# A change to a kernel

A Trainium2 kernel in Tile. Each change is traced through the code before it is run; then its result is given, and at the end why.

## The inputs

From the reference program:

~~~python
D_MODEL = 1024
BATCH = 1
SEQ = 1024
DEPTH = 1
DEC_BATCH = 1
DEC_SEQ = 512
PAST_LEN = 128
MIX_WIDTH = D_MODEL
MLA_HEADS = 8
QK_NOPE = 64
QK_ROPE = 32
V_HEAD = 64
MLA_WIDTH = MLA_HEADS * V_HEAD
Q_LORA = 256
KV_LORA = 256
FNET_GROUPS = 4
FNET_WIDTH = MIX_WIDTH - MLA_WIDTH
FNET_GROUP_DIM = FNET_WIDTH // FNET_GROUPS
IN_COLS = Q_LORA + KV_LORA + QK_ROPE + FNET_WIDTH
D_FF = 2816
CONV_W = 3
ROPE_THETA = 10000.0
RMS_EPS = 1e-6
Q_BLOCK = 128
ATTN_SCALE = 1.0 / math.sqrt(QK_NOPE + QK_ROPE)
kernel_name = "hybrid_mla_fnet_convffn_encoder"
_drawn_inputs = setup_inputs
def setup_inputs(seed: int = 0) -> dict:
    key = jax.random.key(seed)
    ks = jax.random.split(key, 20)
    f32 = jnp.float32
    def nrm(k, shape, fan_in):
        return jax.random.normal(k, shape, f32) * (fan_in ** -0.5)
    def gain(k, dim):
        return 1.0 + 0.02 * jax.random.normal(k, (DEPTH, dim), f32)
    return {
        "x_prompt": jax.random.normal(ks[0], (BATCH, SEQ, D_MODEL), f32),
        "x_sample": jax.random.normal(ks[1], (DEC_BATCH, DEC_SEQ, D_MODEL), f32),
        "g_pre_mix": gain(ks[2], D_MODEL),
        "w_in": nrm(ks[3], (DEPTH, D_MODEL, IN_COLS), D_MODEL),
        "g_q": gain(ks[4], Q_LORA),
        "w_uq": nrm(ks[5], (DEPTH, Q_LORA, MLA_HEADS * (QK_NOPE + QK_ROPE)), Q_LORA),
        "g_kv": gain(ks[6], KV_LORA),
        "w_ukv": nrm(ks[7], (DEPTH, KV_LORA, MLA_HEADS * (QK_NOPE + V_HEAD)), KV_LORA),
        "w_fnet": nrm(ks[8], (DEPTH, FNET_GROUPS, FNET_GROUP_DIM, FNET_GROUP_DIM), FNET_GROUP_DIM),
        "w_out": nrm(ks[9], (DEPTH, MIX_WIDTH, D_MODEL), MIX_WIDTH),
        "g_post_mix": gain(ks[10], D_MODEL),
        "g_pre_ffn": gain(ks[11], D_MODEL),
        "w_gate": nrm(ks[12], (DEPTH, D_MODEL, D_FF), D_MODEL),
        "w_up": nrm(ks[13], (DEPTH, D_MODEL, D_FF), D_MODEL),
        "conv_w": nrm(ks[14], (DEPTH, CONV_W, D_FF), CONV_W),
        "conv_b": 0.01 * jax.random.normal(ks[15], (DEPTH, D_FF), f32),
        "w_down": nrm(ks[16], (DEPTH, D_FF, D_MODEL), D_FF),
        "g_post_ffn": gain(ks[17], D_MODEL),
    }
def setup_inputs(seed=0):
    import zlib
    import numpy as np
    out = dict(_drawn_inputs(seed))
    spreads = {}
    factors = {'g_pre_mix': 3.33,
     'g_q': 8.0,
     'g_kv': 8.0,
     'g_post_mix': 3.536,
     'g_pre_ffn': 3.388,
     'conv_b': 22.834,
     'g_post_ffn': 17.762}
    for name, (base, spread) in spreads.items():
        noise = np.random.default_rng([zlib.crc32(name.encode()), seed]).standard_normal(out[name].shape)
        drawn = base * np.exp(spread * noise) if base else spread * noise
        out[name] = __import__('jax').numpy.asarray(drawn.astype(out[name].dtype))
    for name, factor in factors.items():
        out[name] = (out[name] * factor).astype(out[name].dtype)
    return out
~~~

## The kernel

This version passes the check below. Parts that the changes do not touch are left out, as marked.

~~~python
import math
from contextlib import ExitStack
import concourse.bass as bass
import concourse.tile as tile
from concourse import mybir
from concourse.masks import make_identity
from concourse._compat import with_exitstack
F32 = mybir.dt.float32
F32R = mybir.dt.float32r
AF = mybir.ActivationFunctionType
ALU = mybir.AluOpType
AX = mybir.AxisListType
PSUM = bass.MemoryType.PSUM
DRAM = bass.MemoryType.DRAM
P = 128
D = 1024
KT = D // P
S_LONG = 1024
S_SHORT = 512
HEADS = 8
NOPE = 64
ROPE = 32
LORA = 256
GROUPS = 4
D_FF = 2816
NJ = D_FF // P
EPS = 1e-6
ORDER = (7, 0, 1, 2, 3, 4, 5, 6)
ATTN_SCALE = 1.0 / math.sqrt(NOPE + ROPE)
NPG = 51
# ... lines 31 to 35 left out
def kernel_body(
    ctx: ExitStack,
    tc: tile.TileContext,
    x_prompt, x_sample, g_pre_mix, w_in, g_q, w_uq, g_kv, w_ukv, w_fnet, w_out,
    g_post_mix, g_pre_ffn, w_gate, w_up, conv_w, conv_b, w_down, g_post_ffn,
    t_rope, t_sel, t_dft, t_dft_l, t_dft_s,
    y_prompt, y_sample,
):
    nc = tc.nc
    w_in, w_uq, w_ukv, w_fnet, w_out = w_in[0], w_uq[0], w_ukv[0], w_fnet[0], w_out[0]
    w_gate, w_up, conv_w, w_down = w_gate[0], w_up[0], conv_w[0], w_down[0]
    sb = ctx.enter_context(tc.tile_pool(name="sb", bufs=1))
    psp = ctx.enter_context(tc.tile_pool(name="psp", bufs=1, space=PSUM))
    dr = ctx.enter_context(tc.tile_pool(name="dr", bufs=1, space=DRAM))
    uid = [0]
    def nm(base):
        uid[0] += 1
        return f"{base}_{uid[0]}"
    def pg(shape, dt, base):
        return sb.tile(shape, dt, tag="pg", bufs=NPG, name=nm(base))
    def small(base, n=1, bufs=8):
        return sb.tile([P, n], F32, tag=f"sm_{base}", bufs=bufs, name=nm(base))
    def ps1(base):
        return psp.tile([P, 512], F32, tag="ps", bufs=4, name=nm(base))
    def ps2(base):
        return psp.tile([P, 1024], F32, tag="ps2", bufs=2, name=nm(base))
    def f32(ap):
        return ap.bitcast(F32)
    mm = nc.tensor.matmul
    def load(dst, src):
        nc.sync.dma_start(dst, src)
    def store(dst, src):
        nc.sync.dma_start(dst, src)
    pending = [[], []]
    def store_later(dst, src):
        pending[1].append((dst, src))
    def flush(keep=0):
        pending[0] += pending[1][:0 if keep else len(pending[1])]
        for dst, src in pending[0]:
            store(dst, src)
        pending[:] = [pending[1] if keep else [], []]
    def split(hi, lo, src, lo_eng=None):
        nc.scalar.copy(hi, src)
        (lo_eng or nc.gpsimd).tensor_tensor(out=lo, in0=src, in1=f32(hi), op=ALU.subtract)
    ident = sb.tile([P, P], F32, name="ident")
    make_identity(nc, ident)
    sel = sb.tile([P, P], F32, name="sel")
    mhalf = sb.tile([P, 2], F32, name="mhalf")
    nc.vector.memset(mhalf, -0.5)
    mone = sb.tile([P, 1], F32, name="mone")
    nc.vector.memset(mone, -1.0)
    par = sb.tile([P, P], F32, name="par")
    first_row = {}
    def load_params(col, entries):
        rows = pg([P, P], F32, "parr")
        row = 0
        for keys, ap, n in entries:
            load(rows[row:row + n, :], ap.rearrange("(k p) -> k p", p=P))
            step = n // len(keys)
            for i, key in enumerate(keys):
                first_row[key] = col + row + i * step
            row += n
        return col, row, rows
    def finish_params(col, row, rows):
        pt0 = ps1("pt0")
        nc.tensor.transpose(pt0[:, 0:row], rows[0:row, :], ident[0:row, 0:row])
        nc.vector.tensor_copy(par[:, col:col + row], pt0[:, 0:row])
    def param(key, i):
        c = first_row[key] + i
        return par[:, c:c + 1]
    def rstd(ss, n, cols=1):
        v = small("v", cols)
        nc.vector.tensor_scalar(out=v, in0=ss, scalar1=1.0 / n, scalar2=EPS, op0=ALU.mult, op1=ALU.add)
        r = small("r", cols)
        nc.gpsimd.tensor_tensor(out=r, in0=v, in1=mhalf[:, 0:cols], op=ALU.pow)
        return r
    def transposed_split(blocks, col, gcol, base):
        pt = ps1(base)
        for b in range(4):
            nc.tensor.transpose(pt[:, b * P:(b + 1) * P], blocks[b][:, col:col + P], ident)
        t = pg([P, 2, 512], F32R, base)
        nc.scalar.activation(t[:, 0, :], pt, AF.Copy, scale=gcol)
        nc.vector.scalar_tensor_tensor(out=t[:, 1, :], in0=pt, scalar=gcol, in1=f32(t[:, 0, :]), op0=ALU.mult, op1=ALU.subtract)
        return t
    def seq(x, y, S, tdft, name):
# ... lines 121 to 124 left out
        q.mixT = dr.tile([D, S], F32, name=f"mixT_{name}")
        q.x1 = dr.tile([S, D], F32, name=f"x1_{name}")
# ... lines 127 to 132 left out
    def load_x(q, c, blocks=range(4)):
        xs = []
        for b in blocks:
            t0 = c * 512 + b * P
            xb = pg([P, D], F32, "xb")
            load(xb, q.x[t0:t0 + P, :])
            xs.append(xb)
        return xs
    def norm_x(xs):
        for xb in xs:
            junk = pg([P, D], F32, "junk")
            ss = small("ss")
            nc.scalar.activation(junk, xb, AF.Square, accum_out=ss)
            r = rstd(ss, D)
            nc.vector.tensor_scalar(out=xb, in0=xb, scalar1=r, scalar2=None, op0=ALU.mult)
    def prep_win(w, k, raw, eng):
        hi = pg([P, 1024], F32R, "winh")
        lo = pg([P, 1024], F32R, "winl")
        split(hi, lo, raw, eng)
        w.t.append((hi, lo))
    def load_win(k):
        raw = pg([P, 1024], F32, "winr")
        load(raw[:, 0:512], w_in[k * P:(k + 1) * P, 0:512])
        load(raw[:, 512:1024], w_in[k * P:(k + 1) * P, 544:1056])
        return raw
    def prep_win_kr(w):
        krr = pg([P, KT, 32], F32, "krr")
        load(krr, w_in[:, 512:544].rearrange("(k p) c -> p k c", p=P))
        w.kr = pg([P, KT, P], F32R, "krw")
        nc.scalar.copy(w.kr[:, :, 0:32], krr)
        nc.gpsimd.tensor_tensor(out=w.kr[:, :, 64:96], in0=krr, in1=f32(w.kr[:, :, 0:32]), op=ALU.subtract)
        for o in (0, 64):
            nc.gpsimd.tensor_copy(w.kr[:, :, o + 32:o + 48], f32(w.kr[:, :, o + 16:o + 32]))
            nc.gpsimd.tensor_copy(w.kr[:, :, o + 48:o + 64], f32(w.kr[:, :, o:o + 16]))
    def transpose_blocks(xs, k, bs, t):
        pt = ps1("hT")
        n = len(bs) * P
        for i, b in enumerate(bs):
            nc.tensor.transpose(pt[:, i * P:(i + 1) * P], xs[b][:, k * P:(k + 1) * P], ident)
        s, g = slice(bs[0] * P, bs[0] * P + n), param("pre", k)
        nc.scalar.activation(t[:, 0, s], pt[:, 0:n], AF.Copy, scale=g)
        nc.vector.scalar_tensor_tensor(out=t[:, 1, s], in0=pt[:, 0:n], scalar=g, in1=f32(t[:, 0, s]), op0=ALU.mult, op1=ALU.subtract)
    def transpose_x1(xs, k):
        return transposed_split(xs, k * P, param("pre", k), "hT")
    def in_products(w, hT, bs, outs, ks=range(KT)):
        for k in ks:
            wh, wl = w.t[k]
            for b, o in zip(bs, outs):
                s = slice(b * P, (b + 1) * P)
                for part, ww in ((0, wh), (0, wl), (1, wh)):
                    for i in range(2):
                        mm(o[i], hT[k][:, part, s], ww[:, i * 512:(i + 1) * 512],
                           start=(k == 0 and part == 0 and ww is wh), stop=(k == KT - 1 and part == 1))
    def pair_out(wide):
        if wide:
            t = ps2("pc")
            return t[:, 0:512], t[:, 512:1024]
        return ps1("pc"), ps1("pf")
    def in_finish(q, c, b, o, cb):
# ... lines 192 to 196 left out
        for i in range(2):
            hs = slice(i * LORA, (i + 1) * LORA)
            nc.scalar.activation(cn[:, hs], pc[:, hs], AF.Square, accum_out=ss[:, i:i + 1])
        r = rstd(ss, LORA, 2)
        for i in range(2):
            hs = slice(i * LORA, (i + 1) * LORA)
# ... lines 203 to 219 left out
    def key_rope(q, c, w, hT, cs4):
        pk = ps1("pk")
        for k in range(KT):
            mm(pk, w.kr[:, k, :], hT[k][:, 0, :], start=(k == 0), stop=False)
            mm(pk, w.kr[:, k, :], hT[k][:, 1, :], start=False, stop=(k == KT - 1))
        km = pg([P, 512], F32, "km")
        nc.vector.tensor_tensor(out=km, in0=pk, in1=cs4[:, c * 512:(c + 1) * 512], op=ALU.mult)
        return km
    def key_rope_finish(q, c, km):
        if q.kr is None:
            q.kr = pg([P, q.S], F32, "kr")
        pk2 = ps1("pk2")
        mm(pk2, sel, km, start=True, stop=True)
        nc.scalar.copy(q.kr[:, c * 512:(c + 1) * 512], pk2)
    def transpose_c(q, c, cb):
        for t in range(4):
            q.c[t][c] = transposed_split(cb, t * P, param("q", t) if t < 2 else param("kv", t - 2), "cT")
# ... lines 237 to 251 left out
    def fourier_load(q, n):
        raw = pg([P, 2, q.tdft.shape[3]], F32, "tr")
        load(raw, q.tdft[n])
        q.traw[n] = raw
    def fourier_table(q, n, eng=None):
        w = q.tdft.shape[3]
        if 4 * w <= 1024:
            t = pg([P, 2, 2, w], F32R, "th")
            th, tl = t[:, 0], t[:, 1]
        else:
            th = pg([P, 2, w], F32R, "th")
            tl = pg([P, 2, w], F32R, "tl")
        split(th, tl, q.traw[n], eng)
        q.tab[n] = (th, tl)
    def fourier_operand(q, key):
        eh = pg([P, 2, 512], F32R, "eh")
        el = pg([P, 2, 512], F32R, "el")
        split(eh, el, q.fold[key], nc.vector)
        q.ops[key] = (eh, el)
    def fourier_fold(q):
        a, b = q.fold["s", 0], q.fold["s", 1]
        for key, op in (("e", ALU.add), ("o", ALU.subtract)):
            t = q.fold[key] = pg([P, 2, 512], F32, "ff")
            nc.gpsimd.tensor_tensor(out=t, in0=a, in1=b, op=op)
    def fourier_positions(q, g):
        H, Q = q.S // 2, q.S // 4
        gs = slice(g * P, (g + 1) * P)
        yh = pg([P, 2, 2, Q], F32R, "yh")
        yl = pg([P, 2, 2, Q], F32R, "yl")
        py = [ps1("py"), ps1("py")]
        def products(i, cols, terms, first, last):
            o = py[i][:, cols]
            for z, (key, j, n, m, tc) in enumerate(terms):
                (eh, el), (th, tl) = q.ops[key], q.tab[n]
                a = first and z == 0
                mm(o, eh[:, j, gs], th[:, m, tc], start=a, stop=False)
                mm(o, eh[:, j, gs], tl[:, m, tc], start=False, stop=False)
                mm(o, el[:, j, gs], th[:, m, tc], start=False, stop=(last and z == len(terms) - 1))
        full = slice(0, H)
        if q.C == 1:
            for i, key in enumerate("sd"):
                products(i, full, [((key, 0), n, n, i, full) for n in range(2)], True, True)
        else:
            products(1, full, [(("d", 0), n, 0, n, full) for n in range(2)], True, False)
            for c, key in enumerate("eo"):
                cs = slice(c * Q, (c + 1) * Q)
                products(0, cs, [(key, n, 2, n, cs) for n in range(2)], True, True)
            products(1, full, [(("d", 1), n, 1, n, full) for n in range(2)], False, True)
        for i in range(2):
            src, dh, dl = py[i][:, full], yh[:, :, i, :], yl[:, :, i, :]
            if q.C == 2 and i == 0:
                src = src.rearrange("p (c t j) -> p c t j", c=2, t=2)
                dh, dl = (t.rearrange("p t (j c) -> p c t j", c=2) for t in (dh, dl))
            else:
                src = src.rearrange("p (t j) -> p t j", t=2)
            nc.scalar.copy(dh, src)
            nc.vector.tensor_tensor(out=dl, in0=src, in1=f32(dh), op=ALU.subtract)
        return yh, yl
    def fourier_channels(q, g, w, y):
        S, H, Q = q.S, q.S // 2, q.S // 4
        norm = 1.0 / math.sqrt(S * P)
        gs = slice(g * P, (g + 1) * P)
        yh, yl = y
        yh2, yl2 = (t.rearrange("p t i j -> p t (i j)") for t in y)
        def product(o, i, yhi, ylo):
            mm(o, w.hi[:, i, gs], yhi, start=True, stop=False)
            mm(o, w.hi[:, i, gs], ylo, start=False, stop=False)
            mm(o, w.lo[:, i, gs], yhi, start=False, stop=True)
        pv = ps1("pv")
        product(pv[:, 0:H], 1, yh2[:, 1, :], yl2[:, 1, :])
        pu = ps1("pu")
        product(pu[:, 0:H], 0, yh2[:, 0, :], yl2[:, 0, :])
        px = ps1("px")
        product(px[:, 0:2], 0, yh2[:, 1, 0:2], yl2[:, 1, 0:2])
        vs = pg([P, H], F32, "vs")
        nc.scalar.mul(vs, pv[:, 0:H], norm)
        nc.vector.memset(vs[:, 0:1], 0.0)
        fT = pg([P, S], F32, "fT")
        def stt(o, a, b, op):
            nc.vector.scalar_tensor_tensor(out=o, in0=a, scalar=norm, in1=b, op0=ALU.mult, op1=op)
        stt(fT[:, 0:H:2], pu[:, 0:Q], vs[:, 0:Q], ALU.subtract)
        stt(fT[:, 1:H:2], pu[:, Q:H], vs[:, Q:H], ALU.subtract)
        stt(fT[:, S - 2:H:-2], pu[:, 1:Q], vs[:, 1:Q], ALU.add)
        stt(fT[:, S - 1:H:-2], pu[:, Q:H], vs[:, Q:H], ALU.add)
        nc.scalar.mul(fT[:, H:H + 1], px[:, 0:1], norm)
        store(q.mixT[512 + g * P:512 + (g + 1) * P, :], fT)
    def fourier_steps(q, w):
        y = [None] * GROUPS
        def positions(g):
            y[g] = fourier_positions(q, g)
        def channels(g):
            fourier_channels(q, g, w, y[g])
        steps = [lambda: positions(0)]
        for g in range(GROUPS):
            if g + 1 < GROUPS:
                steps.append(lambda g=g: positions(g + 1))
            steps.append(lambda g=g: channels(g))
        return steps
    def load_attention(ws, w, cols):
        for kt in range(2):
            raw = pg([P, HEADS, cols], F32, "wqkvr")
            load(raw, w[kt * P:(kt + 1) * P, :].rearrange("p (h c) -> p h c", h=HEADS))
            ws.append(raw)
    def prep_attention_kv(w, wkv):
        w.q, w.k, w.v = [], [], []
        for kt in range(2):
            raw = wkv[kt]
            t = pg([P, 2, HEADS, 64], F32R, "wv")
            split(t[:, 0], t[:, 1], raw[:, :, 64:128], nc.vector)
            w.v.append(t.rearrange("p t h c -> p t (h c)"))
            t = pg([P, 2, HEADS, 64], F32R, "wk")
            for d0, s0, n in ((0, ORDER[0], 1), (1, 0, HEADS - 1)):
                split(t[:, 0, d0:d0 + n], t[:, 1, d0:d0 + n], raw[:, s0:s0 + n, 0:64])
            w.k.append(t.rearrange("p t h c -> p t (h c)"))
    def prep_attention_q(w, wq):
        for kt in range(2):
            raw = wq[kt]
            arr = pg([P, HEADS, P], F32, "wqa")
            for odd in range(2):
                src = raw[:, odd::2, :]
                dst = arr[:, odd::2, :]
                n0, r0 = (0, 64) if odd else (64, 0)
                nc.vector.tensor_copy(dst[:, :, n0:n0 + 64], src[:, :, 0:64])
                nc.vector.tensor_copy(dst[:, :, r0:r0 + 32], src[:, :, 64:96])
                nc.vector.tensor_copy(dst[:, :, r0 + 32:r0 + 48], src[:, :, 80:96])
                nc.vector.tensor_copy(dst[:, :, r0 + 48:r0 + 64], src[:, :, 64:80])
            hi = pg([P, HEADS, P], F32R, "wqh")
            lo = pg([P, HEADS, P], F32R, "wql")
            split(hi, lo, arr)
            w.q.append((hi, lo))
        w.cs = []
        for i in range(2):
            t = pg([P, S_LONG], F32, "cs")
            load(t, t_rope[i])
            w.cs.append(t)
    def attention_values(q, w, blocks=None):
        for b in blocks or range(q.KB):
            c, s = b // 4, slice((b % 4) * P, (b % 4 + 1) * P)
            pv = ps1("pv")
            for kt in range(2):
                ct = q.c[2 + kt][c]
                mm(pv, ct[:, 0, s], w.v[kt][:, 0, :], start=(kt == 0), stop=False)
                mm(pv, ct[:, 0, s], w.v[kt][:, 1, :], start=False, stop=False)
                mm(pv, ct[:, 1, s], w.v[kt][:, 0, :], start=False, stop=(kt == 1))
            t = pg([P, 4, 4, 64], F32R, "vc")
            src = pv.rearrange("p (a b c) -> p a b c", a=4, b=2)
            nc.scalar.copy(t[:, :, 0:4:3, :], src)
            nc.vector.tensor_tensor(out=t[:, :, 1:3, :], in0=src, in1=f32(t[:, :, 0:4:3, :]), op=ALU.subtract)
            q.vc[b] = t.rearrange("p a b c -> p a (b c)")
    def attention_keys(q):
        S, C = q.S, q.C
        for odd in range(2):
            rows = slice(64, P) if odd else slice(0, 64)
            if C == 1:
                t = pg([P, 2, S], F32R, "kt")
                hi, lo = t[:, 0, :], t[:, 1, :]
            else:
                hi, lo = pg([P, S], F32R, "kt"), pg([P, S], F32R, "kt")
            nc.scalar.copy(hi[rows, :], q.kr[rows, :])
            nc.vector.tensor_tensor(out=lo[rows, :], in0=q.kr[rows, :], in1=f32(hi[rows, :]), op=ALU.subtract)
            q.ks.append((hi, lo))
    def project_k(q, w, i):
        for c in range(q.C):
            pk = ps1("pk")
            s0 = i * P
            for kt in range(2):
                ct = q.c[2 + kt][c]
                mm(pk, w.k[kt][:, 0, s0:s0 + P], ct[:, 0, :], start=(kt == 0), stop=False)
                mm(pk, w.k[kt][:, 0, s0:s0 + P], ct[:, 1, :], start=False, stop=False)
                mm(pk, w.k[kt][:, 1, s0:s0 + P], ct[:, 0, :], start=False, stop=(kt == 1))
            cc = slice(c * 512, (c + 1) * 512)
            for odd in (1, 0):
                rows = slice(0, 64) if odd else slice(64, P)
                hi, lo = q.ks[odd]
                nc.scalar.copy(hi[rows, cc], pk[rows, :])
                nc.vector.tensor_tensor(out=lo[rows, cc], in0=pk[rows, :], in1=f32(hi[rows, cc]), op=ALU.subtract)
    def project_q(q, w, h):
        S = q.S
        if q.C == 1:
            t = pg([P, 2, S], F32R, "qh")
            hi, lo = t[:, 0, :], t[:, 1, :]
        else:
            hi, lo = pg([P, S], F32R, "qh"), pg([P, S], F32R, "ql")
        for c in range(q.C):
            pq = ps1("pq")
            for kt in range(2):
                ct = q.c[kt][c]
                wh, wl = w.q[kt]
                mm(pq, wh[:, h, :], ct[:, 0, :], start=(kt == 0), stop=False)
                mm(pq, wh[:, h, :], ct[:, 1, :], start=False, stop=False)
                mm(pq, wl[:, h, :], ct[:, 0, :], start=False, stop=(kt == 1))
            cc = slice(c * 512, (c + 1) * 512)
            t = pg([P, 512], F32, "qt")
            nc.vector.tensor_tensor(out=t, in0=pq, in1=w.cs[h % 2][:, cc], op=ALU.mult)
            split(hi[:, cc], lo[:, cc], t, nc.vector if q.C == 1 else None)
        q.qt[h] = (hi, lo)
    def scores(q, h, c, b, pr):
        S = q.S
        qh, ql = q.qt[h]
        kh, kl = q.ks[h % 2]
        s = slice(c * 512 + b * P, c * 512 + (b + 1) * P)
        sc = ps2("sc")
        halves = [slice(i * 512, (i + 1) * 512) for i in range(q.C)]
        for st, mv, a, z in ((qh, kh, True, False), (qh, kl, False, False), (ql, kh, False, True)):
            for hs in halves:
                mm(sc[:, hs], st[:, s], mv[:, hs], start=a, stop=z)
        mx = small("mx")
        sm = small("sm")
        nc.vector.tensor_reduce(out=mx, in_=sc[:, 0:S], op=ALU.max, axis=AX.X, negate=True)
        nc.scalar.activation(pr, sc[:, 0:S], AF.Exp, bias=mx, scale=1.0, accum_out=sm)
        rs = small("rs")
        nc.gpsimd.tensor_tensor(out=rs, in0=sm, in1=mone, op=ALU.pow)
        nc.gpsimd.tensor_tensor(out=pr, in0=pr, in1=rs.to_broadcast([P, S]), op=ALU.mult)
    def transpose_p(q, prs, kb):
        pt = ps1("pt")
        for b in range(4):
            nc.tensor.transpose(pt[:, b * P:(b + 1) * P], prs[b][:, kb * P:(kb + 1) * P], ident)
        t = pg([P, 2, 512], F32R, "pT")
        nc.scalar.copy(t[:, 0, :], pt)
        nc.vector.tensor_tensor(out=t[:, 1, :], in0=pt, in1=f32(t[:, 0, :]), op=ALU.subtract)
        return t
    def values(q, h, kb, t, pa):
        st = q.vc[kb][:, h // 2, (h % 2) * P:(h % 2 + 1) * P]
        mm(pa, st, t[:, 0, :], start=(kb == 0), stop=False)
        mm(pa, st, t[:, 1, :], start=False, stop=(kb == q.KB - 1))
    def attention_finish(q, h, c, pa):
        rows, other = (slice(64, P), slice(0, 64)) if h % 2 else (slice(0, 64), slice(64, P))
        t = pg([P, 512], F32, "at")
        nc.scalar.copy(t[rows, :], pa[other, :])
        nc.vector.tensor_tensor(out=t[rows, :], in0=pa[rows, :], in1=t[rows, :], op=ALU.add)
        store(q.mixT[h * 64:(h + 1) * 64, c * 512:(c + 1) * 512], t[rows, :])
    def attention(seqs, w, late, hooks):
        units = [(q, h, c) for q in seqs for h in ORDER for c in range(q.C)]
        LAG = 4
        queue = []
        prev = None
        def weigh():
            q, h, c, kb, t, pa = queue.pop(0)
            values(q, h, kb, t, pa)
            if kb == q.KB - 1:
                attention_finish(q, h, c, pa)
        for i in range(len(units) + 1):
            cur = units[i] if i < len(units) else None
            if cur is None:
                while queue:
                    weigh()
                rest = late()
# ... lines 499 to 501 left out
            for b in range(4):
                if cur is not None:
# ... lines 504 to 513 left out
                    prs.append(pr)
                    if after is not None and after[2] == 0:
                        if b == 0:
                            project_q(after[0], w, after[1])
                        if b == 3 and after[1] % 2 == 1 and after[1] != ORDER[0]:
                            project_k(after[0], w, (after[1] + 1) // 2)
                        if b == 3 and after[1] == ORDER[0]:
                            attention_keys(after[0])
                            project_k(after[0], w, 0)
                if prev is not None:
                    q, h, c, ps = prev
                    per = q.KB // 4
                    for kb in range(b * per, (b + 1) * per):
# ... lines 527 to 530 left out
                        if len(queue) > LAG:
                            weigh()
                if cur is None and b == 0:
                    rest()
            prev = (*cur, prs) if cur is not None else None
        while queue:
            weigh()
    def load_wout(k):
        raw = pg([P, D], F32, "wor")
        load(raw, w_out[k * P:(k + 1) * P, :])
        return raw
    def prep_wout(raw, eng=None):
        hi = pg([P, D], F32R, "woh")
        lo = pg([P, D], F32R, "wol")
        split(hi, lo, raw, eng)
        return hi, lo
    def broadcast_gain(g):
        t = pg([P, D], F32, "gb")
        load(t, g.to_broadcast([P, D]))
        return t
    def mix_load(q, c):
        raws = []
        for k in range(0, KT, 2):
            raw = pg([P, 2, 512], F32, "mtr")
            load(raw, q.mixT[k * P:(k + 2) * P, c * 512:(c + 1) * 512].rearrange("(k p) s -> p k s", p=P))
            raws.append(raw)
        return raws
    def mix_operands(raws):
        mt = []
        for k, raw in enumerate(raws):
            hi = pg([P, 2, 512], F32R, "mth")
            lo = pg([P, 2, 512], F32R, "mtl")
            split(hi, lo, raw, nc.vector if k % 2 else nc.gpsimd)
            mt += [(hi[:, 0], lo[:, 0]), (hi[:, 1], lo[:, 1])]
        return mt
    HALVES = (slice(0, 512), slice(512, 1024))
    def out_product(b, mt, w):
        s = slice(b * P, (b + 1) * P)
        pm = ps2("pm")
        for k in range(KT):
            ah, al = mt[k]
            wh, wl = w[k]
            for st, mv in ((ah, wh), (ah, wl), (al, wh)):
                for hs in HALVES:
                    mm(pm[:, hs], st[:, s], mv[:, hs], start=(k == 0 and st is ah and mv is wh), stop=(k == KT - 1 and st is al))
        return pm
    def out_finish(q, c, b, pm, gb):
# ... lines 578 to 582 left out
        nc.scalar.activation(m, pm, AF.Square, accum_out=ss)
        r = rstd(ss, D)
        nc.vector.scalar_tensor_tensor(out=m, in0=pm, scalar=r, in1=gb, op0=ALU.mult, op1=ALU.mult)
        nc.vector.tensor_tensor(out=xb, in0=xb, in1=m, op=ALU.add)
        store(q.x1[t0:t0 + P, :], xb)
        ss = small("ss")
        nc.scalar.activation(m, xb, AF.Square, accum_out=ss)
        r = rstd(ss, D)
        nc.vector.tensor_scalar(out=m, in0=xb, scalar1=r, scalar2=None, op0=ALU.mult)
        return m
    def out_block(q, c, b, mt, w, gb):
        return out_finish(q, c, b, out_product(b, mt, w), gb)
    def transpose_h2(q, c, hb):
        for k in range(KT):
            q.h2[k][c] = transposed_split(hb, k * P, param("ffn", k), "h2T")
    def tt(eng, o, a, b, op):
        eng.tensor_tensor(out=o, in0=a, in1=b, op=op)
    def combine_left(a11, a12, a21, a22, base, eng):
        s12, s34 = pg([P, 2, 512], F32, base), pg([P, 2, 512], F32, base)
        n = a11.shape[1]
        s = [t[:, i, 0:n] for t in (s12, s34) for i in range(2)]
        tt(eng, s[0], a21, a22, ALU.add)
        tt(eng, s[1], s[0], a11, ALU.subtract)
        tt(eng, s[2], a11, a21, ALU.subtract)
        tt(eng, s[3], a12, s[1], ALU.subtract)
        return s12, s34
    def combine_right(b11, b12, b21, b22, base, eng, eng2=None):
        t12, t34 = pg([P, 2, 512], F32, base), pg([P, 2, 512], F32, base)
        tt(eng, t12[:, 0, :], b12, b11, ALU.subtract)
        tt(eng, t12[:, 1, :], b22, t12[:, 0, :], ALU.subtract)
        tt(eng2 or eng, t34[:, 0, :], b22, b12, ALU.subtract)
        tt(eng2 or eng, t34[:, 1, :], b21, t12[:, 1, :], ALU.subtract)
        return t12, t34
    def operand(src, base, eng):
        t = pg([P, 2, 512], F32R, base)
        split(t[:, 0, :], t[:, 1, :], src, eng)
        return t
    NPAIR = NJ // 2
    A11, A12, A22, S1, S2, S3, S4 = range(7)
    left = [dr.tile([7, P, 768], F32, name=f"left_{p}") for p in range(NPAIR)]
    def load_weight(w, j):
        raw = pg([P, KT, P], F32, "wr")
        load(raw, w[:, j * P:(j + 1) * P].rearrange("(k p) c -> p k c", p=P))
        return raw
    def convolve(g, t, j, S):
        nc.scalar.activation(t, g, AF.Identity, scale=param("w1", j), bias=param("cb", j))
        nc.vector.scalar_tensor_tensor(out=t[:, 1:S], in0=g[:, 0:S - 1], scalar=param("w0", j), in1=t[:, 1:S], op0=ALU.mult, op1=ALU.add)
        nc.vector.scalar_tensor_tensor(out=t[:, 0:S - 1], in0=g[:, 1:S], scalar=param("w2", j), in1=t[:, 0:S - 1], op0=ALU.mult, op1=ALU.add)
        nc.scalar.activation(t, t, AF.Gelu_apprx_tanh)
    class ShortGateUp:
        AHEAD = 3
        def __init__(self, q):
            self.q = q
            self.order = [(kind, j) for j in range(NJ) for kind in "gu"]
            self.done = 0
            self.ready = {}
            self.pair = None
        def prepare(self, upto):
            while self.done < min(upto, len(self.order)):
                kind, j = key = self.order[self.done]
                raw = load_weight(w_gate if kind == "g" else w_up, j)
                hi = pg([P, KT, P], F32R, "wh")
                lo = pg([P, KT, P], F32R, "wl")
                split(hi, lo, raw, nc.vector if kind == "u" else nc.gpsimd)
                self.ready[key] = (hi, lo)
                self.done += 1
        def product(self, kind, j, o):
            self.prepare(self.order.index((kind, j)) + 1 + self.AHEAD)
            hi, lo = self.ready.pop((kind, j))
            for k in range(KT):
                for st, part in ((hi, 0), (hi, 1), (lo, 0)):
                    mm(o, st[:, k, :], self.q.h2[k][0][:, part, :], start=(k == 0 and st is hi and part == 0), stop=(k == KT - 1 and st is lo))
            return o
        def unit(self, j):
            S = self.q.S
# ... lines 658 to 665 left out
            if j % 2:
                p, H, ta = j // 2, S // 2, self.pair
                s = combine_left(ta[:, 0, 0:H], ta[:, 1, 0:H], ta[:, 0, H:S], ta[:, 1, H:S], "sa", nc.vector)
                o = left[p].rearrange("i p c -> p i c")[:, :, 512:768]
                store_later(o[:, A11:A12 + 1, :], ta[:, :, 0:H])
# ... lines 671 to 673 left out
    class LongGateUp:
        def __init__(self, q):
            self.q = q
            self.a = [[None] * 4 for _ in range(7)]
            self.raw, self.w = {}, {}
            self.t = None
# ... lines 680 to 696 left out
        def left_operands(self, kk, n):
            for i, src in self.parts[n]:
                self.a[i][kk] = operand(src, "hl", nc.vector if i % 2 else nc.gpsimd)
        def fetch(self, j):
            if j < NJ and j not in self.raw:
                self.raw[j] = load_weight(w_gate, j), load_weight(w_up, j)
        def weight_steps(self, j):
# ... lines 704 to 710 left out
            def step(n):
                if n == "b11":
                    box["t"] = combine_right(b11, b12, b21, b22, "wt", nc.gpsimd)
                t12, t34 = box["t"]
                src = dict(b11=b11, t2=t12[:, 1, :], b21=b21, t1=t12[:, 0, :], t3=t34[:, 0, :], t4=t34[:, 1, :], b22=b22)[n]
                w[n] = operand(src, "wx", nc.vector if n in ("t1", "b22") else nc.gpsimd)
            return [lambda n=n: step(n) for n in ("b11", "t2", "b21", "t1", "t3", "t4", "b22")]
        def product(self, o, i, w, start, stop):
            for kk in range(4):
                a, s = self.a[i][kk], slice(kk * P, (kk + 1) * P)
                for wp, ap in ((0, 0), (0, 1), (1, 0)):
                    mm(o, w[:, wp, s], a[:, ap, :], start=(start and kk == 0 and wp == 0 and ap == 0), stop=(stop and kk == 3 and wp == 1), skip_group_check=True)
        def unit(self, j, down=None):
            S = self.q.S
# ... lines 725 to 770 left out
            p, t1, t2 = j // 2, self.t, t
            s = combine_left(t1[:, 0:512], t2[:, 0:512], t1[:, 512:S], t2[:, 512:S], "sa", nc.vector)
            if down is not None:
                down.raw["aw", 0, p] = s[0][:, 0:1, :]
# ... lines 775 to 780 left out
    class Down:
        AHEAD = 9
        BLOCKS = (4, 5, 0, 1, 2, 3)
        ORDER = (
            (S1, "t1", True), (S2, "t2", True), (A22, "t4", True), (A11, (0, 0), True), (A12, (1, 0), False), (S3, "t3", True), (S4, (1, 1), True),
        )
        def __init__(self, short, long):
            self.rows = [(long, b * P, 512 + b * P) for b in range(4)] + [(short, b * P, 256 + b * P) for b in range(2)]
            self.keys = [(n, p) for n in range(7) for p in range(NPAIR)]
            self.done = self.fetched = 0
            self.raw, self.ready, self.comb = {}, {}, {}
        def fetch(self, upto):
            while self.fetched < min(upto, len(self.keys)):
                n, p = key = self.keys[self.fetched]
                i, what, _ = self.ORDER[n]
                if p % 2 == 0 and ("aw", n, p) not in self.raw:
                    self.raw["aw", n, p] = self.left(i, range(p, min(p + 2, NPAIR)), slice(0, 512), "raw")
                if p % 4 == 0:
# ... lines 799 to 812 left out
        def left(self, i, ps, cols, base):
            ra = pg([P, len(ps), cols.stop - cols.start], F32, base)
            for z, p in enumerate(ps):
                load(ra[:, z, :], left[p][i, :, cols])
            return ra
        def both(self, ra, base):
            hi, lo = (pg(list(ra.shape), F32R, base) for _ in range(2))
            split(hi, lo, ra, nc.vector)
            return hi, lo
        def right(self, n, p, what):
# ... lines 823 to 825 left out
            if what == "t3":
                tt(nc.vector, rb[:, 1, :], rb[:, 1, :], rb[:, 0, :], ALU.subtract)
                return rb[:, 1, :]
            if what == "t1" and p % 2 == 0:
                self.comb[p // 2] = pg([P, 2, 512], F32, "tc")
            t = self.comb[p // 2][:, p % 2, :]
            if what == "t1":
                tt(nc.vector, t, rb[:, 1, :], rb[:, 0, :], ALU.subtract)
            else:
                tt(nc.vector, t, rb, t, ALU.subtract)
            return t
        def prepare(self, upto):
            self.fetch(upto)
            while self.done < min(upto, len(self.keys)):
                n, p = self.keys[self.done]
                if p % 2 == 0:
                    self.wide = self.both(self.raw.pop(("aw", n, p)), "aw")
                if p % 4 == 0:
                    self.narrow = self.both(self.raw.pop(("an", n, p)), "an")
                w = operand(self.right(n, p, self.ORDER[n][1]), "bw", nc.gpsimd)
                self.ready[n, p] = ([t[:, p % 2, :] for t in self.wide], [t[:, p % 4, :] for t in self.narrow], w)
                self.done += 1
        def products(self, o, b, ops, start, stop):
            wide, narrow, w = ops
            (ah, al), s = (wide, b) if b < 4 else (narrow, b - 4)
            s = slice(s * P, (s + 1) * P)
            for st, wp in ((ah, 0), (ah, 1), (al, 0)):
                mm(o, st[:, s], w[:, wp, :], start=(start and st is ah and wp == 0), stop=(stop and st is al), skip_group_check=True)
        def banks(self):
            wide = ps2("po2")
            return [ps1("po") for _ in range(4)] + [wide[:, 0:512], wide[:, 512:1024]]
        def halves(self, base):
            t = [pg([P, 2, 512], F32, base) for _ in range(3)]
            return [t[b // 2][:, b % 2, :] for b in range(6)]
        def run(self):
            self.junk = pg([P, D], F32, "junk")
            last = 6
            blocks = self.BLOCKS
            for n in range(last):
                if self.ORDER[n][2]:
                    bk = self.banks()
                for p in range(NPAIR):
                    at = n * NPAIR + p
                    self.fetch(at + 3 + self.AHEAD)
                    self.prepare(at + 1 + min(self.AHEAD, 6 + 2 * at))
                    ops = self.ready.pop((n, p))
                    for b in range(6):
                        self.products(bk[b], b, ops, self.ORDER[n][2] and p == 0, p == NPAIR - 1)
                    flush()
                    if n == 5 and p % 2 == 0:
                        self.start_first(c11[p // 2], ss[p // 2])
                if n == 0:
                    m5 = self.halves("m5")
                    for b in range(6):
                        nc.scalar.copy(m5[b], bk[b])
                elif n == 1:
                    u1 = self.halves("u1")
                    for b in range(6):
                        nc.scalar.copy(u1[b], bk[b])
                elif n == 2:
                    m4 = self.halves("m4")
                    for b in range(6):
                        nc.scalar.copy(m4[b], bk[b])
                elif n == 3:
                    for b in range(6):
                        tt(nc.vector, u1[b], bk[b], u1[b], ALU.add)
                    for b in range(6):
                        for m in (m4, m5):
                            tt(nc.gpsimd, m[b], u1[b], m[b], ALU.add)
                elif n == 4:
                    self.gb = broadcast_gain(g_post_ffn)
                    c11, ss = self.halves("c11"), [small("ssd", 2) for _ in range(6)]
                    for b in range(6):
                        nc.scalar.copy(c11[b], bk[b])
                elif n == 5:
                    c2 = {}
                    for b in blocks:
                        c2[b] = pg([P, 2, 512], F32, "c2")
                        for i, m in enumerate((m4, m5)):
                            tt(nc.vector, c2[b][:, i, :], bk[b], m[b], ALU.add)
            self.prepare(len(self.keys))
            bk = self.banks()
            flush()
            xb = self.residual(blocks[0], 1)
            for i, b in enumerate(blocks):
                nxt = self.residual(blocks[i + 1], 1) if i < 5 else None
                for p in range(NPAIR):
                    self.products(bk[b], b, self.ready[last, p], p == 0, p == NPAIR - 1)
                    if i < 3 and p in (2, 7):
                        k = blocks[2 * i + p // 7]
                        self.finish_second(k, c2[k])
                self.finish_first(b, bk[b], m5[b], c11[b], ss[b], xb)
                xb = nxt
        def residual(self, b, i):
            q, t0 = self.rows[b][0], self.rows[b][i]
            xb = pg([P, D], F32, "x1")
            load(xb, q.x1[t0:t0 + P, :])
            return xb
        def finish_second(self, b, c):
            q, _, t0 = self.rows[b]
            c = c.rearrange("p i c -> p (i c)")
            xb = self.residual(b, 2)
            ss = small("ss")
            nc.scalar.activation(self.junk, c, AF.Square, accum_out=ss)
            tt(nc.gpsimd, c, c, self.gb, ALU.mult)
            r = rstd(ss, D)
            nc.vector.scalar_tensor_tensor(out=xb, in0=c, scalar=r, in1=xb, op0=ALU.mult, op1=ALU.add)
            store(q.y[t0:t0 + P, :], xb)
        def start_first(self, c, ss):
            nc.scalar.activation(self.junk[:, 0:512], c, AF.Square, accum_out=ss[:, 0:1])
            tt(nc.gpsimd, c, c, self.gb[:, 0:512], ALU.mult)
        def finish_first(self, b, po, u, c11, ss, xb):
            q, t0, _ = self.rows[b]
            c = pg([P, 512], F32, "c12")
            tt(nc.vector, c, po, u, ALU.add)
            nc.scalar.activation(self.junk[:, 0:512], c, AF.Square, accum_out=ss[:, 1:2])
            sa = small("ss")
            tt(nc.vector, sa, ss[:, 0:1], ss[:, 1:2], ALU.add)
            tt(nc.vector if b in self.BLOCKS[-2:] else nc.gpsimd, c, c, self.gb[:, 512:1024], ALU.mult)
            r = rstd(sa, D)
            for h, hs in ((c11, HALVES[0]), (c, HALVES[1])):
                nc.vector.scalar_tensor_tensor(out=xb[:, hs], in0=h, scalar=r, in1=xb[:, hs], op0=ALU.mult, op1=ALU.add)
                store(q.y[t0:t0 + P, hs], xb[:, hs])
    short = seq(x_sample, y_sample, S_SHORT, t_dft_s, "s")
    long = seq(x_prompt, y_prompt, S_LONG, t_dft_l, "l")
    chunks = [(short, 0), (long, 0), (long, 1)]
    win = Ctx()
    win.t = []
    xs, raws = [], []
    for b in range(4):
        xs += load_x(*chunks[0], (b,))
        if b == 0:
            pre = load_params(0, [(("pre",), g_pre_mix[0], KT)])
        raws.append(load_win(b))
    raws += [load_win(k) for k in range(4, KT)]
    hT = [pg([P, 2, 512], F32R, "hT") for _ in range(KT)]
    first = [pair_out(True), pair_out(True)]
    norm_x(xs[0:1])
    finish_params(*pre)
    prep_win(win, 0, raws[0], nc.vector)
    transpose_blocks(xs, 0, (0,), hT[0])
    norm_x(xs[1:2])
    in_products(win, hT, (0,), first[0:1], (0,))
    prep_win(win, 1, raws[1], nc.vector)
    transpose_blocks(xs, 1, (0,), hT[1])
    in_products(win, hT, (0,), first[0:1], (1,))
    prep_win(win, 2, raws[2], nc.gpsimd)
    for k in range(2):
        transpose_blocks(xs, k, (1,), hT[k])
        in_products(win, hT, (1,), first[1:2], (k,))
    for k in range(2, KT):
        transpose_blocks(xs, k, (0, 1), hT[k])
        if k + 1 < KT:
            prep_win(win, k + 1, raws[k + 1], nc.gpsimd if k % 2 else nc.vector)
        in_products(win, hT, (0, 1), first, (k,))
        if k in (2, 3):
            norm_x(xs[k:k + 1])
        if k >= 4:
            for i in (2 * k - 8, 2 * k - 7):
                transpose_blocks(xs, i, (2, 3), hT[i])
    prep_win_kr(win)
    load(sel, t_sel)
    rest = load_params(KT, [
        (("ffn",), g_pre_ffn[0], KT), (("q",), g_q[0], 2), (("kv",), g_kv[0], 2),
        (("w0", "w1", "w2"), conv_w.rearrange("i f -> (i f)"), 3 * NJ), (("cb",), conv_b[0], NJ),
    ])
    cs4 = pg([P, S_LONG], F32, "cs4")
    load(cs4, t_rope[2])
    prev = None
    fs = []
    def between0():
        wf.append(prep_fourier())
        for n in range(2):
            fourier_load(short, n)
            fourier_table(short, n, nc.vector if n % 2 else nc.gpsimd)
        for key in "sd":
            fourier_operand(short, (key, 0))
        fs.extend(fourier_steps(short, wf[0]))
    def between1():
        load_attention(wkvr, w_ukv, NOPE + 64)
        for f in fs[:3]:
            f()
    def between2():
        for f in fs[3:7]:
            f()
        for n in (0, 2):
            fourier_load(long, n)
    def between3():
        prep_attention_kv(wa, wkvr)
        fourier_fold(long)
        fs[7]()
        fourier_table(long, 0)
    wf, wkvr, wqr = [], [], []
    wa = Ctx()
    between = [between0, between1, between2, between3]
    for i, (q, c) in enumerate(chunks):
        if i + 1 < len(chunks):
            xs = load_x(*chunks[i + 1])
        cb = Blocks()
        blocks = [0, 1, 2, 3]
        if i == 0:
            for b, o in enumerate(first):
                in_finish(q, c, b, o, cb)
            blocks = [2, 3]
        for b in blocks:
            o = pair_out(not (i == 0 and b == 2))
            in_products(win, hT, (b,), (o,))
            if b == 3 and i + 1 < len(chunks):
                nxt = [transpose_x1(xs, k) for k in range(2)]
            in_finish(q, c, b, o, cb)
            if b == 0 and i == 1:
                finish_params(*rest)
            if b == 0 and prev is not None:
                key_rope_finish(prev[0], prev[1], prev[3])
                transpose_c(*prev[:3])
            if b == 2 and i + 1 < len(chunks):
                norm_x(xs)
            if i == 2:
                between[b]()
        cur = hT
        if i + 1 < len(chunks):
            hT = nxt + [transpose_x1(xs, k) for k in range(2, KT)]
        else:
            transpose_c(q, c, cb)
        km = key_rope(q, c, win, cur, cs4)
        prev = (q, c, cb, km)
    fourier_load(long, 1)
    load_attention(wqr, w_uq, NOPE + ROPE)
    fourier_operand(long, ("d", 0))
    fourier_table(long, 2)
    for key in "eo":
        fourier_operand(long, key)
    attention_values(short, wa)
    key_rope_finish(prev[0], prev[1], prev[3])
    fourier_table(long, 1)
    fourier_operand(long, ("d", 1))
    for i, f in enumerate(fourier_steps(long, wf[0])):
        f()
        if i == 1:
            prep_attention_q(wa, wqr)
            attention_keys(short)
    project_k(short, wa, 0)
    project_q(short, wa, ORDER[0])
    gb1 = broadcast_gain(g_post_mix)
    wo = []
    hooks = {}
    def at(unit, f):
        hooks.setdefault(unit, []).append(f)
    box = {}
    raws = {}
    def wload(k):
        raws[k] = load_wout(k)
    def wsplit(k):
        wo.append(prep_wout(raws[k], nc.vector if k % 2 else nc.gpsimd))
    for k, load_at, split_at in (
        (0, (5, 0, 0), (5, 1, 2)), (1, (5, 1, 0), (6, 0, 2)), (2, (6, 1, 2), (7, 0, 0)), (3, (6, 1, 2), (7, 0, 1)),
        (4, (6, 1, 3), (7, 0, 2)), (5, (7, 0, 0), (7, 0, 3)), (6, (7, 0, 1), (7, 1, 0)), (7, (7, 0, 2), (7, 1, 1)),
    ):
        at(("l", *load_at), lambda k=k: wload(k))
        at(("l", *split_at), lambda k=k: wsplit(k))
    for b in range(8):
        at(("s", b // 2, 0, b % 2 * 2), lambda b=b: attention_values(long, wa, (b,)))
    at(("l", 7, 1, 0), lambda: box.update(mr=mix_load(short, 0), mt=[]))
    at(("l", 7, 1, 3), lambda: box["mt"].extend(mix_operands(box["mr"][0:2])))
    gu_short, gu_long = ShortGateUp(short), LongGateUp(long)
    def mix_short():
        mt = box["mt"]
        mt += mix_operands(box["mr"][2:4])
        hb = box["hb"] = []
        for b in range(3):
            hb.append(out_block(short, 0, b, mt, wo, gb1))
            if b == 1:
                gu_short.prepare(2)
        return lambda: hb.append(out_block(short, 0, 3, mt, wo, gb1))
    attention((short, long), wa, mix_short, hooks)
    short.h2 = [[None] for _ in range(KT)]
    transpose_h2(short, 0, box["hb"])
    hb = ([], [])
    steps = {}
    steps[1] = [lambda: box.update(mr=mix_load(long, 0))]
    steps[2] = [lambda: box.update(mt=mix_operands(box["mr"]))]
    def blocks(c, bs):
        for b in bs:
            hb[c].append(out_block(long, c, b, box["mt"], wo, gb1))
    def last_block():
        raws = mix_load(long, 1)
        pm = out_product(3, box["mt"], wo)
        box["mt"] = mix_operands(raws)
        hb[0].append(out_finish(long, 0, 3, pm, gb1))
    steps[3] = [lambda: blocks(0, range(2))]
    steps[4] = [lambda: blocks(0, (2,)), last_block]
    steps[5] = [lambda: blocks(1, range(2))]
    steps[6] = [lambda: blocks(1, range(2, 4))]
    for kk in range(4):
        steps[8 + 3 * kk] = [lambda kk=kk: gu_long.left(kk, hb)]
        steps[9 + 3 * kk] = [lambda kk=kk: gu_long.left_operands(kk, slice(0, 4))]
        steps[10 + 3 * kk] = [lambda kk=kk: gu_long.left_operands(kk, slice(4, 7))]
    steps.setdefault(NJ - 2, []).append(lambda: gu_long.fetch(0))
    steps.setdefault(NJ - 1, []).extend([lambda: [f() for f in gu_long.weight_steps(0)], lambda: gu_long.fetch(1)])
    for j in range(NJ):
        for f in steps.get(j, ()):
            f()
        gu_short.unit(j)
    down = Down(short, long)
    for j in range(NJ):
        gu_long.unit(j, down if j == NJ - 1 else None)
    down.run()
def _tables():
    import numpy as np
    f4 = np.float32
    pos = np.arange(S_LONG, dtype=f4)
    inv = (f4(10000.0) ** (-np.arange(0, ROPE, 2, dtype=f4) / f4(ROPE))).astype(f4)
    ang = (pos[:, None] * inv[None, :]).astype(f4)
    cos, sin = np.cos(ang).T.astype(f4), np.sin(ang).T.astype(f4)
    one = np.ones((64, S_LONG), f4)
    rot = np.concatenate([cos, cos, -sin, sin])
    rope = np.stack([
        np.concatenate([rot, one]) * f4(ATTN_SCALE),
        np.concatenate([one, rot]) * f4(ATTN_SCALE),
        np.concatenate([rot, rot]),
    ]).astype(f4)
    r = np.arange(P)
    sel = (r[:, None] % 32 == r[None, :] % 32).astype(f4)
    a = 2 * np.pi * ((r[:, None] * r[None, :]) % P) / P
    dft = np.stack([np.cos(a), np.sin(a)]).astype(f4)
    out = [np.ascontiguousarray(rope), sel, dft]
    for S in (S_LONG, S_SHORT):
        H, Q = S // 2, S // 4
        n, j = np.arange(H), np.arange(Q)
        ae = 2 * np.pi * ((n[:, None] * j[None, :]) % H) / H
        ao = 2 * np.pi * ((n[:, None] * (2 * j + 1)[None, :]) % S) / S
        se = np.sin(ae)
        se[:, 0] = np.where(n % 2, -1.0, 1.0)
        odd = np.concatenate([np.cos(ao), np.sin(ao)], 1).reshape(H // P, P, H)
        if S == S_SHORT:
            even = np.concatenate([np.cos(ae), se], 1).reshape(H // P, P, H)
            t = np.stack([even, odd], 2)
        else:
            even = np.concatenate([np.cos(ae[:, 0::2]), se[:, 0::2], np.cos(ae[:, 1::2]), se[:, 1::2]], 1)[:Q].reshape(Q // P, P, H)
            t = np.concatenate([odd, even]).reshape(3, 2, P, H).transpose(0, 2, 1, 3)
        out.append(np.ascontiguousarray(t).astype(f4))
    return out
_INS = ['x_prompt', 'x_sample', 'g_pre_mix', 'w_in', 'g_q', 'w_uq', 'g_kv', 'w_ukv', 'w_fnet', 'w_out',
        'g_post_mix', 'g_pre_ffn', 'w_gate', 'w_up', 'conv_w', 'conv_b', 'w_down', 'g_post_ffn']
_TABLES = ['t_rope', 't_sel', 't_dft', 't_dft_l', 't_dft_s']
_OUTS = [((1, S_LONG, D), 'float32'), ((1, S_SHORT, D), 'float32')]
def kernel(**inputs):
    import numpy as _np
    import concourse.bacc as _bacc
    import concourse.tile as _tile
    from concourse import mybir as _mybir
    from concourse.bass_utils import run_bass_kernel_spmd as _run
    nc = _bacc.Bacc("TRN2", target_bir_lowering=False, num_devices=1)
    arrays, args = {}, []
    feeds = [(n, _np.ascontiguousarray(inputs[n])) for n in _INS] + list(zip(_TABLES, _tables()))
    for name, a in feeds:
        arrays[f"in_{name}_dram"] = a
        args.append(nc.dram_tensor(f"in_{name}_dram", a.shape, _mybir.dt.from_np(a.dtype), kind="ExternalInput").ap())
    for i, (shape, dtype) in enumerate(_OUTS):
        dt = _mybir.dt.from_np(_np.dtype(dtype))
        args.append(nc.dram_tensor(f"out_{i}_dram", shape, dt, kind="ExternalOutput").ap())
# ... lines 1187 to 1191 left out
~~~

## The check

Each version is built for the chip and then run in the instruction-level simulator with its race detector on. The run must end, and the outputs must be finite and agree with the reference within bounds. A version can fail by a data race, a semaphore race, a deadlock, NaN or inf, wrong values, a read of memory that it has not written, or a refusal by the build. The simulator fills memory that was never written with NaN and refuses most reads of bytes that still belong to an earlier tile. Tile gives a tile its slot at its first write; tiles of one tag take their slots in the order in which the code first writes them, while other ready work may be reordered; a deadlock over slots is found when the kernel is built.

## Change 1, to the kernel above

~~~diff
--- before.py
+++ after.py
@@ -380,6 +380,7 @@
             split(hi, lo, arr)
             w.q.append((hi, lo))
         w.cs = []
+    def load_rope(w):
         for i in range(2):
             t = pg([P, S_LONG], F32, "cs")
             load(t, t_rope[i])
@@ -1002,7 +1003,6 @@
             fourier_operand(short, (key, 0))
         fs.extend(fourier_steps(short, wf[0]))
     def between1():
-        load_attention(wkvr, w_ukv, NOPE + 64)
         for f in fs[:3]:
             f()
     def between2():
@@ -1011,7 +1011,6 @@
         for n in (0, 2):
             fourier_load(long, n)
     def between3():
-        prep_attention_kv(wa, wkvr)
         fourier_fold(long)
         fs[7]()
         fourier_table(long, 0)
@@ -1040,6 +1039,14 @@
                 transpose_c(*prev[:3])
             if b == 2 and i + 1 < len(chunks):
                 norm_x(xs)
+            if i == 1 and b == 0:
+                load_attention(wkvr, w_ukv, NOPE + 64)
+            if i == 1 and b == 1:
+                prep_attention_kv(wa, wkvr)
+            if i == 1 and b == 1:
+                load_attention(wqr, w_uq, NOPE + ROPE)
+            if i == 1 and b == 2:
+                prep_attention_q(wa, wqr)
             if i == 2:
                 between[b]()
         cur = hT
@@ -1050,7 +1057,6 @@
         km = key_rope(q, c, win, cur, cs4)
         prev = (q, c, cb, km)
     fourier_load(long, 1)
-    load_attention(wqr, w_uq, NOPE + ROPE)
     fourier_operand(long, ("d", 0))
     fourier_table(long, 2)
     for key in "eo":
@@ -1062,7 +1068,7 @@
     for i, f in enumerate(fourier_steps(long, wf[0])):
         f()
         if i == 1:
-            prep_attention_q(wa, wqr)
+            load_rope(wa)
             attention_keys(short)
     project_k(short, wa, 0)
     project_q(short, wa, ORDER[0])
~~~

### Trace

1. The diff, hunk by hunk.
 - `prep_attention_q` loses the two `cs` loads. A new `load_rope(w)` takes them (tag `pg`, two `[P, 1024]` F32 tiles).
 - `between1` loses `load_attention(wkvr, w_ukv, 128)`, and `between3` loses `prep_attention_kv`.
 - In the chunk loop at `i == 1`: b=0 loads `w_ukv`, b=1 splits it and loads `w_uq`, b=2 runs `prep_attention_q`. All of these are `pg` tiles.
 - After the loop, the `w_uq` load goes. At Fourier step 1, `prep_attention_q` becomes `load_rope(wa)`.

2. Names and bytes. `wf, wkvr, wqr = [], [], []` and `wa = Ctx()` stand before the loop, so the moved calls find them. `prep_attention_kv` reads `wkvr[0..1]`, appended at b=0. `prep_attention_q` reads `wqr[0..1]`, appended at b=1. `w.cs = []` is set at i=1, b=2, `load_rope` appends later, and `project_q` first reads `w.cs[h % 2]` after that. The loads read only external inputs. Each value is unchanged, and no operand changes its engine or memory.

3. Residency. `pg` is one tag with `NPG = 51` slots. Before the change, the `w_ukv` raws appeared at i=2, b=1. Now at i=1, b=1 `wv` and `wk` give two tiles each, with raws released afterwards: 4 lasting. At i=1, b=2 `wqh` and `wql` give two pairs: 4 lasting. `wqa` and the raws are transient. Their readers (`attention_values`, `project_k`, `project_q`) all come after the chunk loop. So 8 slots are held from i=1, b=2 through the rest of that chunk and all of the next. Is there room?

4. Live `pg` tiles near the end of i=1, leaving out the next chunk's hT:
 - `win.t`: 8 pairs, still read at i=2: 16.
 - `w.kr` (read by `key_rope` at i=1 and i=2) and `cs4`: 2. Running 18.
 - current `hT`, read by `in_products` and then by `key_rope(q, c, win, cur, cs4)`: 8. Running 26.
 - `xs` from `load_x(*chunks[2])`, read by every `transpose_x1`: 4. Running 30.
 - short's `q.c`, written by `transpose_c(*prev[:3])` at b=0: 4, and short's `kr`: 1. Running 35.
 - short's folds `("s",0)` and `("d",0)`, read by `fourier_operand` in `between0` at i=2: 2. Running 37.
 - long chunk 0's Fourier half, 512 tokens by 512 columns of F32: at least 2. Running 39.
 - `cb` of the current chunk, 512 tokens by 512 columns, read by `transpose_c` at i=2, b=0: at least 2. Running 41.
 The body of `in_finish` and the `Blocks` class are partly left out. The last three entries are therefore lower bounds from the data that printed readers need later, at 4 KiB a slot.

5. The old sum: 41 plus 8 next hT is 49, within 51, which agrees with a kernel that builds. The new sum: 41 + 8 + 8 = 57, six too many. An excess alone is not yet a deadlock, because a first write may merely wait for a release. Which release could come?

6. Slots left for the next hT: 51 - 41 - 8 = 2. At b=3, `nxt = [transpose_x1(xs, k) for k in range(2)]` takes both. The next hT, k=2, comes from `hT = nxt + [transpose_x1(xs, k) for k in range(2, KT)]`. Its first write is `nc.scalar.activation(t[:, 0, :], pt, AF.Copy, scale=gcol)`, and it needs a 52nd slot. Candidate releases:
 - `xs`: freed only after the k=7 transposes.
 - current `hT`: freed only after `key_rope`'s matmuls.
 - `cb`, short's folds, `win`: readers at i=2, and those readers (`in_products` on the new hT, `transposed_split` for `cT`, `eh`/`el`) sit behind the blocked tiles.
 - short's `q.c`, `wv`, `wk`, `wqh`, `wql`: readers after the loop.

7. Can the scheduler run `key_rope`'s matmuls ahead and free the 8 old hT tiles? They write `pk = ps1("pk")`, tag `ps`, `bufs=4`, and tiles of one tag are first written in code order. `pt` for k=2..7 precede `pk` in that tag. Each `pt` is released only once both its hT writes have run, and those need `pg` slots. With k=2 blocked, the `pt` of k=2, 3, 4, 5 fill the four `ps` slots. The `pt` of k=6 finds none, and `pk` stands behind it. If only the last three hT tiles were short, `pk` could get a bank and the release would follow. Here six are short.

8. The cycle is closed: hT(k=2) waits for a `pg` slot, the nearest holders (old hT) wait for `key_rope`, `key_rope` waits for a `ps` slot, the `ps` slots are held by `pt` 2..5, and `pt` 2 waits for hT(k=2). The x blocks are also held, since transposes k=6 and 7 cannot start.

9. Sensitivity to the unseen bodies. With four `cb` tiles instead of two, the block comes earlier. To escape, the live set would have to be at least two slots smaller than 41. The folds and `cb` hold 2 tiles each at full density, so that would require one of these values to live outside `pg`, while `fourier_fold` makes folds in `pg` and `transposed_split` transposes `cb` directly on TensorE, hence from SBUF (the Trainium skill's PSUM page says TensorE cannot read PSUM).

10. Remaining places. Transients at i=1, b=2 (one `junk` at a time, then `wqa` with the raws) come to about 51: 41 + 4 kv + 2 raws + `wqa` + first pair = 50, then a raw goes. That stretch may just squeeze through, so the chunk's end is the firm failure. The post-loop move of `load_rope` delays only a load that `project_q` waits on, and is harmless.

11. Weighing: values, operands and orderings are sound. The single fault is slot demand, 57 against 51, with the escape blocked by the four-slot `ps` tag. It does not depend on timing and would be found when the kernel is built. The forecast is a deadlock over slots; the residual doubt is the left-out `in_finish` and `Blocks`.

Verdict before the run: it deadlocks (chance of passing: 5 in 100).

### Result

The version deadlocked.

~~~text
DeadlockException: Deadlock detected!
Tile hT_207_1059 (needed by I-1060, InstActivation from kernel.py::117) is waiting for a slot of tag 'pg' of pool 'sb' (bufs=51); all of that tag's slots are held by cT_151_750, cT_153_758, cT_155_766, cT_157_774, cn_142_726, cn_171_909, cs4_78_398, fd_98_491, fs_97_490, hT_117_580, hT_119_588, hT_124_607, hT_126_615, hT_128_623, hT_130_631, hT_132_639, hT_134_647, hT_200_1033, hT_202_1041, kr_148_741, krw_76_384, winh_29_144, winh_36_166, winh_39_180, winh_44_209, winh_51_238, winh_58_267, winh_63_298, winh_68_329, winl_30_145, winl_37_167, winl_40_181, winl_45_210, winl_52_239, winl_59_268,  [cut]
Tile hT_214_1086 (needed by I-1087, InstMatmult from kernel.py::115) is waiting for a slot of tag 'ps' of pool 'psp' (bufs=4); all of that tag's slots are held by hT_206_1054, hT_208_1062, hT_210_1070, hT_212_1078.
Tile pc_269_1375 (needed by I-1376, InstMatmult from kernel.py::184) is waiting for a slot of tag 'ps2' of pool 'psp' (bufs=2); all of that tag's slots are held by pc_220_1121, pc_252_1253.
If the tiles on a line above must be live at the same time, raise bufs= for their tag or give some of them another tag.
  line 1193, in kernel: with _tile.TileContext(nc, schedule_with_timeline_sim=True) as tc:
~~~

## Why change 1 failed

Another version passed the same check. Against the failing version:

~~~diff
--- before.py
+++ after.py
@@ -380,7 +380,6 @@
             split(hi, lo, arr)
             w.q.append((hi, lo))
         w.cs = []
-    def load_rope(w):
         for i in range(2):
             t = pg([P, S_LONG], F32, "cs")
             load(t, t_rope[i])
@@ -942,8 +941,8 @@
             nc.scalar.activation(self.junk[:, 0:512], c, AF.Square, accum_out=ss[:, 1:2])
             sa = small("ss")
             tt(nc.vector, sa, ss[:, 0:1], ss[:, 1:2], ALU.add)
+            r = rstd(sa, D)
             tt(nc.vector if b in self.BLOCKS[-2:] else nc.gpsimd, c, c, self.gb[:, 512:1024], ALU.mult)
-            r = rstd(sa, D)
             for h, hs in ((c11, HALVES[0]), (c, HALVES[1])):
                 nc.vector.scalar_tensor_tensor(out=xb[:, hs], in0=h, scalar=r, in1=xb[:, hs], op0=ALU.mult, op1=ALU.add)
                 store(q.y[t0:t0 + P, hs], xb[:, hs])
@@ -1013,7 +1012,6 @@
     def between3():
         fourier_fold(long)
         fs[7]()
-        fourier_table(long, 0)
     wf, wkvr, wqr = [], [], []
     wa = Ctx()
     between = [between0, between1, between2, between3]
@@ -1043,10 +1041,6 @@
                 load_attention(wkvr, w_ukv, NOPE + 64)
             if i == 1 and b == 1:
                 prep_attention_kv(wa, wkvr)
-            if i == 1 and b == 1:
-                load_attention(wqr, w_uq, NOPE + ROPE)
-            if i == 1 and b == 2:
-                prep_attention_q(wa, wqr)
             if i == 2:
                 between[b]()
         cur = hT
@@ -1057,6 +1051,8 @@
         km = key_rope(q, c, win, cur, cs4)
         prev = (q, c, cb, km)
     fourier_load(long, 1)
+    load_attention(wqr, w_uq, NOPE + ROPE)
+    fourier_table(long, 0)
     fourier_operand(long, ("d", 0))
     fourier_table(long, 2)
     for key in "eo":
@@ -1068,7 +1064,7 @@
     for i, f in enumerate(fourier_steps(long, wf[0])):
         f()
         if i == 1:
-            load_rope(wa)
+            prep_attention_q(wa, wqr)
             attention_keys(short)
     project_k(short, wa, 0)
     project_q(short, wa, ORDER[0])
~~~

The message blames `pg`, 51 slots. At the end of `i == 1` the holders are 16 `winh`/`winl`, `krw`, `cs4`, 8 current `hT`, 4 x blocks, 4 `cT`, `kr`, `fs_97`/`fd_98`, `cn_142`/`cn_171` and two more (likely long's Fourier half), which is 41. The change adds 4 `wv`/`wk` and 4 `wqh`/`wql`, and `nxt` takes `hT_200` and `hT_202`: 51. The message prints 35 names. The 16 cut off fit the rest.

`hT_207` (k=2) then waits. Its transpose result `hT_206` and those of k=3..5 (`hT_208`, `hT_210`, `hT_212`) fill the four `ps` slots. `hT_214` (k=6) waits, and `pk` of `key_rope` comes after it in that tag. Only `key_rope` would free the old `hT`. The rule, that one tag's tiles are first written in code order, is given with the check, and the message shows its effect.

The repair removes `load_attention(wqr, w_uq, NOPE + ROPE)` and `prep_attention_q(wa, wqr)` from `i == 1` and puts them after the loop. Demand falls to 41 + 4 + 8 = 53. Two `hT` tiles are short, their transposes hold two `ps` slots, `pk` gets one, and eight old `hT` tiles come free. That cures the cycle. The early `w_ukv` work stays. The other differing lines (`load_rope`, `fourier_table(long, 0)`, `rstd` in `finish_first`) come later than this point in the code and do not change the live set there.

On a chip. The build stops while the instructions are being ordered, so no program exists and nothing reaches a chip.

The trace in hindsight. Steps 6 to 8 decided it: two slots for `nxt`, a stop at k=2, and `pk` behind k=6 in `ps`. The message names those tiles, all but `pk`, whose place comes from the code. Recounted, 41, 49 and 57 agree with the printed code and with the message's 51 (41 + 8 + 2). One side remark in step 10 is false: `load_rope(wa)` does not delay the `cs` loads, since it stands at Fourier step 1, where `prep_attention_q` issued them before. It has no bearing on the verdict.

Step 4 took `cb`, the folds and long's half as lower bounds, because `in_finish` is left out. The result settles `cn` at two and short's folds at two, and the total leaves two slots for long's half, whose names are cut. Step 7's remark that three missing tiles would still let `pk` through fits the passing version, which is short by two. Step 10's doubt over the splits at b=2 is settled: the build got past them.

To carry over. When long-lived tiles are prepared earlier under a shared tag, add them to the live set at its fullest point; if it overflows, check whether the work that frees slots can still get its own PSUM slot in its tag's first-write order.
